# A change to a kernel

A Trainium2 kernel in raw Bass. Each change is traced through the code before it is run; then its result is given, and at the end why.

## The inputs

From the reference program:

~~~python
D_MODEL = 1024
BATCH = 1
SEQ = 256
DEPTH = 2
PLE_DIM = 256
N_EVEN = (DEPTH + 1) // 2
N_ODD = DEPTH // 2
DA_HEADS = 4
DA_HEAD_DIM = 64
DA_V_DIM = 2 * DA_HEAD_DIM
DA_QK_WIDTH = DA_HEADS * 2 * DA_HEAD_DIM
DA_WIDTH = DA_HEADS * DA_V_DIM
ROPE_THETA = 500000.0
ROT_DIM = DA_HEAD_DIM // 4
Q_BLOCK = 128
SC_WIDTH = 512
SC_WIDTH_CONV = 3
EVEN_IN_WIDTH = 3 * DA_QK_WIDTH // 2 * 2 // 2 * 0 + DA_QK_WIDTH * 2 + DA_WIDTH + 3 * SC_WIDTH
GM_WIDTH = D_MODEL
GM_GROUPS = 8
GM_GROUP_CH = GM_WIDTH // GM_GROUPS
GM_CHUNK = 128
D_FF = 2816
N_EXPERTS = 8
TOP_K = 2
MOE_BLOCK = 256
RMS_EPS = 1e-6
LN_EPS = 1e-5
HEAD_DIM = 64
D_MIX = D_MODEL
N_MIXERS = 4
N_GROUP_HEADS = D_MIX // (N_MIXERS * HEAD_DIM)
QB = 128
NEG = -1e30
TINY = 1e-30
BIG = 1e9
SWA_HEADS = N_GROUP_HEADS
SWA_KV_HEADS = 2
SWA_WINDOW = 128
MLA_HEADS = N_GROUP_HEADS
MLA_Q_RANK = 3 * D_MODEL // 16
MLA_KV_RANK = D_MODEL // 8
MLA_NOPE = 64
MLA_ROPE = 32
MLA_V = 64
ROPE_THETA_2 = 10000.0
NSA_CMP_LEN = 32
def setup_inputs(seed=0):
    out = dict(first_inputs(seed))
    for name, value in second_inputs(seed + 1).items():
        if name != "x":
            out[name + "_2"] = value
    return out
def setup_inputs(seed=0):
    import zlib
    import numpy as np
    out = dict(_drawn_inputs(seed))
    spreads = {}
    factors = {'ln_ple': 3.44,
     'c_ln_b': 4.944,
     'norm_mix_g_2': 8.0,
     'norm_mlp_g_2': 4.542,
     'b_ada_2': 2.674,
     'swa_sinks_2': 28.112,
     'mla_q_norm_g_2': 8.0,
     'mla_kv_norm_g_2': 8.0,
     'nsa_cmp_pos_k_2': 8.0,
     'nsa_cmp_pos_v_2': 31.15,
     'nsa_cmp_k_w1_2': 4.334,
     'nsa_cmp_k_w2_2': 4.198,
     'final_norm_g_2': 8.293}
    for name, (base, spread) in spreads.items():
        noise = np.random.default_rng([zlib.crc32(name.encode()), seed]).standard_normal(out[name].shape)
        drawn = base * np.exp(spread * noise) if base else spread * noise
        out[name] = jnp.asarray(drawn.astype(out[name].dtype))
    for name, factor in factors.items():
        out[name] = (out[name] * factor).astype(out[name].dtype)
    return out
~~~

## The kernel

This version passes the check below. Parts that the changes do not touch are left out, as marked.

~~~python
import math
from contextlib import ExitStack
import numpy as np
import concourse.bass as bass
from concourse import mybir
F32 = mybir.dt.float32
F32R = mybir.dt.float32r
I32 = mybir.dt.int32
U32 = mybir.dt.uint32
ALU = mybir.AluOpType
ACT = mybir.ActivationFunctionType
AX = mybir.AxisListType
P = 128
D = 1024
S = 256
KT = D // P
QB = S // P
BANK = 512
SLOT = 2048
# ... lines 20 to 25 stand in the diff
F2 = 4 * D
J2 = F2 // 256
# ... lines 28 to 44 left out
W_CIN = W_PLE0 + 5
W_COUT = W_CIN + 8
W_MOE = W_COUT + 4
W_PLE1 = W_MOE + 3 * J1 * NE
W_BLK = W_PLE1 + 5
B_ADA, B_IN, B_V, B_SMALL, B_CMP, B_OUT, B_MLP = 0, 24, 33, 35, 36, 38, 42
# ... lines 51 to 56 stand in the diff
               ("iota", 8), ("c", 8), ("bada", 64), ("mlag", 6), ("pos", 64), ("nsac", 2 * NCMP), ("ident", P),
               ("cmpw2", 2 * 192), ("before", P), ("slot", 2 * P), ("rot0", P), ("rotm", P), ("cosm", S), ("sinm", S),
# ... lines 59 to 75 left out
def build(nc, a, out):
    stream, consts, pos, lam_in, ln_rows, w_s, sinks, bada_rows, fin_row, x_in = (
        a[n] for n in ("stream", "consts", "pos", "lam", "ln_rows", "w_s", "sinks", "bada_rows", "fin_row", "x"))
    with ExitStack() as ctx:
        def sb(name, shape, dt=F32):
            return ctx.enter_context(nc.sbuf_tensor(name, shape, dt))
        def sem(name):
            return ctx.enter_context(nc.semaphore(name))
        ps = ctx.enter_context(nc.psum_tensor("ps", [P, 8, BANK], F32))
        ring = sb("ring", [P, RING, SLOT])
        w_hi = sb("w_hi", [P, PAIRS, HALF], F32R)
        w_lo = sb("w_lo", [P, PAIRS, HALF], F32R)
        x_hi = sb("x_hi", [P, KT, S], F32R)
        x_lo = sb("x_lo", [P, KT, S], F32R)
        h_hi = sb("h_hi", [P, 2, BANK], F32R)
        h_lo = sb("h_lo", [P, 2, BANK], F32R)
        resid = sb("resid", [P, QB, D])
        xT = sb("xT", [P, KT, S])
# ... lines 94 to 100 stand in the diff
        stat = sb("stat", [P, 16])
        neghalf = sb("neghalf", [P, 8])
        soft = sb("soft", [P, 4, 4, 4])
        csilu = sb("csilu", [P, KT])
# ... lines 105 to 119 left out
        place = sb("place", [P, QB, NE + 1])
        gate = sb("gate", [P, QB, NE + 1])
# ... lines 122 to 126 left out
        def col(name, a=0, n=None):
            lo, hi = COLS[name]
            return con[:, lo + a:(lo + a + n if n is not None else hi)]
        ident = col("ident")
# ... lines 131 to 140 left out
        selg = arena[:, 256:512].rearrange("p (b c) -> p b c", b=QB)
        selT = arena[:, 512:768].rearrange("p (b s) -> p b s", b=QB)
        y_rows = arena[:, 1024:2048]
        act_rows = arena[:, 2048:2560].rearrange("p (q n) -> p q n", q=2)
        hid_rows = arena[:, 2560:3072].rearrange("p (q n) -> p q n", q=2)
        zT = arena[:, 0:NT * S].rearrange("p (t s) -> p t s", s=S)
        v2 = arena[:, 4608:5632].rearrange("p (b n) -> p b n", b=QB)
# ... lines 148 to 165 stand in the diff
        hi_ready = sem("hi_ready")
        lo_ready = sem("lo_ready")
        half_done = sem("half_done")
# ... lines 169 to 182 left out
        normed_hi = sem("normed_hi")
        first_rows = sem("first_rows")
        squared = sem("squared")
        normed = sem("normed")
# ... lines 187 to 210 left out
        act_ready = sem("act_ready")
        hid_ready = sem("hid_ready")
# ... lines 213 to 223 left out
        class Pass:
            def __init__(self, name, chunk, landed, hi_ready, lo_ready, done, first_slot):
                self.chunk, self.landed, self.first = chunk, landed, first_slot
                self.hi_ready, self.lo_ready, self.done = hi_ready, lo_ready, done
                self.sel_ready = sem(name + "sel_ready")
                self.gather_ready = sem(name + "gather_ready")
                self.gathered = sem(name + "gathered")
                self.gathered_hi = sem(name + "gathered_hi")
                self.gathered_lo = sem(name + "gathered_lo")
                self.selT_ready = sem(name + "selT_ready")
                self.selT_kept = sem(name + "selT_kept")
                self.act_ready = sem(name + "act_ready")
                self.hid_ready = sem(name + "hid_ready")
                self.hidT_ready = sem(name + "hidT_ready")
                self.hidT_hi = sem(name + "hidT_hi")
                self.hidT_lo = sem(name + "hidT_lo")
                self.y_kept = sem(name + "y_kept")
                self.scattered = sem(name + "scattered")
                self.merged = sem(name + "merged")
        more_landed = [sem(f"more_landed{r}") for r in range(RING)]
        more_hi = sem("more_hi_ready")
        more_lo = sem("more_lo_ready")
# ... lines 246 to 261 left out
        gates_ready = sem("gates_ready")
# ... lines 263 to 273 stand in the diff
        def bc(ap, n):
            return ap.unsqueeze(2).broadcast_to([ap.shape[0], ap.shape[1], n])
        def rep(ap, n):
            return ap.unsqueeze(1).broadcast_to([ap.shape[0], n, ap.shape[1]])
        block = ctx.enter_context(nc.Block())
        @block.sync
        def _(sp):
            sp.dma_start(resid[:, :, :], x_in.rearrange("(b p) n -> p b n", p=P)).then_inc(resid_in, 16)
# ... lines 282 to 288 stand in the diff
                        sp.wait_ge(lo_ready, lap * (2 * RING) + 2 * (r + 1 - RING))
                        sp.dma_start(ring[:, r, :],
                                     stream[bass.ds(lap * RING + r, 1)].rearrange("a p n -> (a p) n"))\
                            .then_inc(landed[r], 16)
# ... lines 293 to 307 stand in the diff
                sp.dma_start(ring[:, n % RING, :], stream[n]).then_inc(landed[n % RING], 16)
            sp.wait_ge(resid_ready, 12)
            sp.dma_start(out.rearrange("(b p) n -> p b n", p=P), rows[:, :, :]).then_inc(out_done, 16)
            sp.wait_ge(out_done, 16)
        @block.tensor
# ... lines 313 to 319 stand in the diff
                return pe.matmul(out_, lhs[1], rhs[0], start=False, stop=stop)
            unsplit = [0]
            def rowsT(k):
                for n in range(4):
# ... lines 324 to 326 left out
                    for i in range(4):
# ... lines 328 to 335 stand in the diff
                    unsplit[0] = 0
            def feature_tile(m, b, i):
                w = half_slot(m, KT)
                for k in range(KT):
# ... lines 340 to 342 left out
                last.then_inc(half_done, 1)
# ... lines 344 to 349 left out
            def row_tile(m, lhs, b0, start, stop, blocks=QB, branch=False):
# ... lines 351 to 357 left out
                last.then_inc(half_done, 1)
# ... lines 359 to 363 left out
            def value_rows(n0):
                for k in range(KT):
# ... lines 366 to 370 left out
                    if k % 2:
                        last.then_inc(half_done, 1)
# ... lines 373 to 463 left out
            def up(n, banks, j, ready):
                if j >= 2:
                    pe.wait_ge(hid_ready, ready(j - 2))
                for s, b in enumerate(banks):
                    for i in range(2):
                        feature_tile(2 * (n + s) + i, b, i)
# ... lines 470 to 530 left out
            cat_transpose(8)
            pe.wait_ge(catT_kept, 6)
# ... lines 533 to 539 stand in the diff
                                     col("router", k * 8, 8), start=k == 0, stop=k == KT - 1)
            last.then_inc(logits_ready, 1)
            pe.wait_ge(member_ready, 1)
            pe.matmul(ps[:, 1, 0:8], col("before"), member[:, 0, :], start=True, stop=True)
            pe.matmul(ps[:, 1, 8:16], col("before"), member[:, 1, :], start=True, stop=False)
# ... lines 545 to 548 left out
            def gather(w, ready):
                pe.wait_ge(w.sel_ready, ready)
                for half_ in range(2):
                    for i in range(4):
                        f = 4 * half_ + i
                        for t in range(QB):
# ... lines 555 to 561 stand in the diff
                        expert(w, turn, x)
            def expert(w, turn_, x):
                def e(per, plus):
                    return turn_ * (2 * per) + (x * per + plus)
                pe.wait_ge(w.gathered_lo, e(2, 2))
# ... lines 567 to 578 stand in the diff
                    for i in range(2):
                        c = 256 * (j % 2) + i * P
                        last = pe.transpose(ps[:, 2, c:c + P], hid_rows[:, j % 2, i * P:(i + 1) * P], ident)
                    last.then_inc(w.hidT_ready, 1)
                def down(i, j):
                    pe.wait_ge(w.hidT_lo, e(J1, j + 1))
                    for kk in range(2):
# ... lines 586 to 590 left out
                        last.then_inc(w.done, 1)
                n = 0
                for j in range(J1 + 1):
                    if j < J1:
                        up(n, j % 2, 0)
                    if j == 1:
                        pe.wait_ge(w.merged, e(1, 1))
                    if j >= 1:
                        turn(j - 1)
                    if j == 2:
                        for t in range(QB):
# ... lines 602 to 608 stand in the diff
                        n += 1
                gather(w, e(1, 2))
                pe.wait_ge(w.selT_kept, e(1, 1))
                pe.wait_ge(w.y_kept, e(2, 2))
                for t in range(QB):
                    for h in range(2):
# ... lines 615 to 623 stand in the diff
                n0 = W_BLK + l * B_ALL
                pe.wait_ge(c_split, l + 1)
# ... lines 626 to 659 left out
                last.then_inc(half_done, 1)
# ... lines 661 to 670 left out
                for which in range(2):
# ... lines 672 to 678 left out
                    for h in range(2):
# ... lines 680 to 684 left out
                        last.then_inc(half_done, 1)
# ... lines 686 to 709 left out
        def _(dve):
            steps = [0]
            def link(ins):
# ... lines 713 to 728 stand in the diff
                return dve.tensor_tensor(lo, src, hi.bitcast(F32), ALU.subtract)
            roots = [0]
            def root(src, n, scale, eps):
                dve.tensor_scalar(stat[:, 0:n], src, scale, eps, ALU.mult, ALU.add).then_inc(root_asked, 1)
# ... lines 733 to 735 left out
            def norm_rows():
# ... lines 737 to 741 left out
                root(stat[:, 8:10], 2, 1.0 / D, RMS_EPS)
                for t in range(QB):
# ... lines 744 to 755 stand in the diff
                    h, t = b // 2, b % 2
                    dve.wait_ge(rowsT_ready, 4 * k + b + 1)
                    src = ps[:, 4 + b, :].rearrange("p (f s) -> p f s", f=4)
                    dst = xT[:, 4 * h:4 * h + 4, t * P:(t + 1) * P]
                    ins = dve.tensor_tensor(dst, src, bc(gain[:, 4 * h:4 * h + 4], P), ALU.mult)
                    if shift is not None:
# ... lines 762 to 770 stand in the diff
            def add_branch(end, gate=None):
                split_to(2 * end + PAIRS - 1)
                ahead[0] = 2 * end + PAIRS
                branches[0] += 1
                for t in range(QB):
                    if t == 0:
                        dve.wait_ge(first_rows, branches[0])
                    else:
                        dve.wait_ge(half_done, 2 * end)
# ... lines 780 to 878 left out
            def keep_cat(count, before, gain=None):
                for n in range(count):
# ... lines 881 to 884 left out
                    hi = x_hi[at].bitcast(F32)
# ... lines 886 to 994 left out
            def split_ple(layer):
                split(h_hi[:, 0, :], h_lo[:, 0, :], col("ple", 2 * S * layer, 2 * S)).then_inc(ple_split, 1)
# ... lines 997 to 1011 left out
            for t in range(QB):
# ... lines 1013 to 1015 left out
                dve.tensor_tensor(v_rows[:, t, :], v_rows[:, t, :], ln_b, ALU.add).then_inc(vn_ready, 1)
            for t in range(QB):
                for half in range(2):
                    dve.wait_ge(spatial_ready, 2 * t + half + 1)
                    for i in range(4):
                        g = 4 * half + i
                        ins = dve.scalar_tensor_tensor(out=rows[:, t, g * P:(g + 1) * P],
                                                       in0=ps[:, 2 * t + half, i * P:(i + 1) * P],
                                                       scalar=col("bs", g, 1), in1=u_rows[:, t, g * P:(g + 1) * P],
                                                       op0=ALU.add, op1=ALU.mult)
            ins.then_inc(heads_ready, 1)
# ... lines 1027 to 1033 stand in the diff
                link(dve.max(top[:, t, :], logit[:, t, :]))
                link(dve.max_index(topi[:, t, :], top[:, t, :], logit[:, t, :]))
                link(dve.tensor_copy(route[:, t, 0, :], topi[:, t, :]))
                ins = dve.tensor_tensor(route[:, t, 1, 0:1], top[:, t, 1:2], top[:, t, 0:1], ALU.subtract)
# ... lines 1038 to 1065 left out
            link(dve.tensor_scalar(member[:, :, :], member[:, :, :], -1000.0, 1000.0, ALU.mult, ALU.add))
            dve.tensor_tensor(place[:, :, 0:NE], place[:, :, 0:NE], member[:, :, :], ALU.add).then_inc(routed, 1)
# ... lines 1068 to 1080 stand in the diff
                                      ps[:, 6 + h, :].rearrange("p (f c) -> p f c", f=4),
                                      bc(gain(4)[:, 4 * h:4 * h + 4], P), ALU.mult).then_inc(w.gathered, 1)
# ... lines 1083 to 1091 stand in the diff
                with dve.Fori(0, NE // 2) as turn:
                    at = [0]
                    for x in range(2):
                        expert(w, turn, x, at)
            def expert(w, turn, x, at):
                def e(per, plus):
                    return turn * (2 * per) + (x * per + plus)
                def ahead(halves):
                    for m in range(at[0], min(x * EH + halves + PAIRS, BODY)):
                        dve.wait_ge(w.hi_ready, turn * BODY + (2 * w.first + m + 1))
                        a = m % 2 * HALF
                        dve.tensor_tensor(w_lo[:, m % PAIRS, :], ring[:, m // 2 % RING, a:a + HALF],
                                          w_hi[:, m % PAIRS, :].bitcast(F32), ALU.subtract).then_inc(w.lo_ready, 1)
                        at[0] = m + 1
                def lo(j):
                    dve.wait_ge(w.hidT_hi, e(J1, j + 1))
                    c = 256 * (j % 2)
                    dve.tensor_tensor(h_lo[:, j % 2, 0:256], ps[:, 2, c:c + 256], h_hi[:, j % 2, 0:256].bitcast(F32),
                                      ALU.subtract).then_inc(w.hidT_lo, 1)
                for j in range(J1):
# ... lines 1112 to 1115 left out
                    dve.wait_ge(w.act_ready, e(J1, j + 1))
                    dve.tensor_tensor(hid_rows[:, j % 2, :], act_rows[:, j % 2, :], ps[:, j % 2, 256:512], ALU.mult)\
                        .then_inc(w.hid_ready, 1)
                    if j == 3:
                        dve.wait_ge(w.selT_ready, e(1, 1))
# ... lines 1121 to 1124 left out
                take(w, [e(2, 3), e(2, 4)])
                for t in range(QB):
                    dve.wait_ge(w.scattered, e(2, t + 1))
# ... lines 1128 to 1137 stand in the diff
            split_ple(1)
            norm(5, gain(5))
            slots_done(W_PLE1 + 5)
# ... lines 1141 to 1150 left out
            for l in range(2):
                n0 = W_BLK + l * B_ALL
                for part in range(4):
                    slots_done(n0 + B_ADA + 4 * (part + 1))
                    for h in range(2):
# ... lines 1156 to 1161 left out
                        dve.tensor_reduce(ada[:, c:c + 4], ff[:, 2, :].rearrange("p (f s) -> p f s", f=4), AX.X,
                                          ALU.add).then_inc(ada_taken, 1)
# ... lines 1164 to 1242 left out
        def _(act):
            steps = [0]
            def link(ins):
# ... lines 1246 to 1263 stand in the diff
                if norms[0]:
                    act.wait_ge(resid_ready, norms[0])
                act.activation(rows[:, 1, :], resid[:, 1, :], ACT.Square, accum_out=stat[:, 9:10]).then_inc(squared, 1)
                norms[0] += 1
            def norm_hi(k):
                square_rows()
                for b in range(4):
                    h, t = b // 2, b % 2
                    act.wait_ge(gained, 4 * k + b + 1)
                    at = slice(None), slice(4 * h, 4 * h + 4), slice(t * P, (t + 1) * P)
                    act.activation(x_hi[at], xT[at], ACT.Copy).then_inc(normed_hi, 1)
# ... lines 1275 to 1283 left out
            act.activation(csilu[:, :], col("c"), ACT.Silu).then_inc(csilu_ready, 1)
            def keep_tiles(dst, count, n0, first=0):
                for s in range(first, count):
                    slots_done(n0 + s + 1)
                    act.activation(dst[:, 2 * s:2 * s + 2, :].rearrange("p a s -> p (a s)"),
                                   ps[:, s % 4, :], ACT.Copy).then_inc(projT_kept, 1)
# ... lines 1290 to 1320 left out
            def keep_cat(count, before, gain=None):
                for n in range(count):
                    act.wait_ge(catT_ready, before + n + 1)
                    t, half = (n, 0) if count == 2 else (n // 2, n % 2)
                    act.activation(x_hi[:, 4 * half:4 * half + 4, t * P:(t + 1) * P],
                                   ps[:, 4 + 2 * t + half, :].rearrange("p (f s) -> p f s", f=4),
                                   ACT.Copy, scale=1.0 if gain is None else gain).then_inc(catT_hi, 1)
            def activations(j, done, func, paired):
                slots_done(done)
                act.activation(acth[:, j % 2, :], ps[:, (2 if paired else 1) * (j % 2), :], func)\
                    .then_inc(act_ready, 1)
# ... lines 1332 to 1342 left out
            act.activation(v1.rearrange("p b n -> p (b n)"), bank(4, 2), ACT.Copy).then_inc(vrows_kept, 1)
# ... lines 1344 to 1360 left out
            norm_hi(3)
            for part, dst in enumerate((u_rows, v_rows)):
                slots_done(W_CIN + 4 * part + 4)
                for b in range(4):
# ... lines 1365 to 1381 stand in the diff
                    for x in range(2):
                        expert(w, turn, x, at)
            def expert(w, turn, x, at):
                def e(per, plus):
                    return turn * (2 * per) + (x * per + plus)
                def ahead(halves):
                    for m in range(at[0], min(x * EH + halves + PAIRS, BODY)):
                        n, a = m // 2, m % 2 * HALF
                        act.wait_ge(w.landed[n % RING],
                                    turn * (16 * (BODY // 2 // RING)) + 16 * (w.first // RING + n // RING + 1))
                        if m >= PAIRS:
                            act.wait_ge(w.done, turn * BODY + (2 * w.first + m + 1 - PAIRS))
                        act.activation(w_hi[:, m % PAIRS, :], ring[:, n % RING, a:a + HALF], ACT.Copy)\
                            .then_inc(w.hi_ready, 1)
                        at[0] = m + 1
                def done(halves):
                    ahead(halves)
                    act.wait_ge(w.done, turn * BODY + (2 * w.first + x * EH + halves))
                ahead(0)
                def hi(j):
                    act.wait_ge(w.hidT_ready, e(J1, j + 1))
                    c = 256 * (j % 2)
                    act.activation(h_hi[:, j % 2, 0:256], ps[:, 2, c:c + 256], ACT.Copy).then_inc(w.hidT_hi, 1)
                for j in range(J1):
# ... lines 1406 to 1409 left out
                    act.activation(act_rows[:, j % 2, :], ps[:, j % 2, 0:256], ACT.Silu).then_inc(w.act_ready, 1)
                    if j == 2:
                        act.wait_ge(w.selT_ready, e(1, 1))
                        act.activation(selT.rearrange("p b s -> p (b s)"), ps[:, 3, 0:256], ACT.Copy)\
                            .then_inc(w.selT_kept, 1)
                ahead(EH - 2)
                hi(J1 - 1)
                done(EH)
                for h in range(2):
# ... lines 1419 to 1429 stand in the diff
            square_rows()
            for l in range(2):
# ... lines 1432 to 1442 left out
                act.activation(flat0[:, 0:2 * S], flat0[:, 0:2 * S], ACT.Sqrt).then_inc(latroot_ready, 1)
# ... lines 1444 to 1448 left out
                act.activation(v2.rearrange("p b n -> p (b n)"), bank(4, 2), ACT.Copy).then_inc(vrows_kept, 1)
# ... lines 1450 to 1452 left out
                act.activation(vm.rearrange("p b n -> p (b n)"), bank(6), ACT.Copy).then_inc(mlaheads_kept, 1)
# ... lines 1454 to 1458 left out
                act.activation(vcmp[0:NCMP, :], ps[0:NCMP, 7, 64:128], ACT.Copy).then_inc(cmp_kept, 1)
# ... lines 1460 to 1480 left out
                pool.tensor_tensor(stat[:, 0:w], stat[:, 0:w], neghalf[:, 0:w], ALU.pow).then_inc(root_ready, 1)
# ... lines 1482 to 1489 stand in the diff
def row_slots(w):
    return [row_tiles(w[j:j + 256], 2) for j in range(0, w.shape[0], 256)]
def swiglu_slots(w1, w3, w2, up_slots):
    a, b, c = up_slots(w1), up_slots(w3), row_slots(w2)
    out = []
    for j in range(J1 + 1):
        if j < J1:
# ... lines 1497 to 1502 stand in the diff
    slots = []
    w = np.asarray(i["a_w_in"])[0]
    slots += tile_slots(w[:, 0:1024]) + tile_slots(w[:, 1536:3072])
# ... lines 1506 to 1508 left out
    slots += swiglu_slots(*(np.asarray(i[n])[0] for n in ("ffn_w1", "ffn_w3", "ffn_w2")), tile_slots)
    pg, pp = np.asarray(i["ple_gate"]), np.asarray(i["ple_proj"])
    slots += row_slots(pg[0]) + row_slots(pp[0])
    w = np.asarray(i["c_w_in"])[0]
# ... lines 1513 to 1520 stand in the diff
        sh1, sc1, g1, sh2, sc2, g2 = (w[:, n * D:(n + 1) * D] for n in range(6))
        for part in (sh1, sc1, sh2, sc2, g1, g2):
            slots += row_slots(part)
# ... lines 1524 to 1562 left out
    stream = np.stack(slots)
# ... lines 1564 to 1652 left out
~~~

## The check

Each version is built for the chip and then run in the instruction-level simulator with its race detector on. The run must end, and the outputs must be finite and agree with the reference within bounds. A version can fail by a data race, a semaphore race, a deadlock, NaN or inf, wrong values, a read of memory that it has not written, or a refusal by the build. The simulator fills memory that was never written with NaN and refuses most reads of bytes that still belong to an earlier tile.

## Change 1, to the kernel above

~~~diff
--- before.py
+++ after.py
@@ -20,6 +20,7 @@
 HALF = SLOT // 2
 RING = 6
 PAIRS = 3
+MOE_PAIRS = 4
 F1 = 2816
 NE = 8
 J1 = F1 // 256
@@ -51,6 +52,33 @@
 B_ALL = B_MLP + 2 * J2
 SLOTS = W_BLK + 2 * B_ALL
 LATENT_SLOTS = 6
+def buffers_of_halves():
+    moe = range(2 * W_MOE, 2 * W_PLE1)
+    buffer = [(m - moe.start) % MOE_PAIRS if m in moe else m % PAIRS for m in range(2 * SLOTS)]
+    held, before = {}, []
+    for m, b in enumerate(buffer):
+        before.append(held.get(b, -1))
+        held[b] = m
+    return buffer, before
+BUFFER, BEFORE = buffers_of_halves()
+def reach(done):
+    m = done
+    while m < 2 * SLOTS and BEFORE[m] < done:
+        m += 1
+    return m
+STEPS = NE * J1
+def up_slot(s):
+    return W_MOE + (3 * s - 1 if s else 0)
+def down_slot(s):
+    return W_MOE + (3 * s + 4 if s < STEPS - 1 else 3 * s + 2)
+def slots_by_expert():
+    out = []
+    for e in range(NE):
+        for j in range(J1 + 1):
+            s = e * J1 + j
+            out += [up_slot(s), up_slot(s) + 1] if j < J1 else []
+            out += [down_slot(s - 1)] if j >= 1 else []
+    return out
 COLS = {}
 _at = 0
 for _n, _w in [("gain", 80), ("subln", 1), ("conv", 12), ("invf", 1), ("bs", 8), ("router", 64),
@@ -94,7 +122,6 @@
         rows = sb("rows", [P, QB, D])
         ff = sb("ff", [P, 3, BANK])
         arena = sb("arena", [P, 8192])
-        score = sb("score", [P, 2, 4, S + 1])
         grow = sb("grow", [P, 2, D])
         con = sb("con", [P, NCOLS])
         ones = sb("ones", [P, P])
@@ -148,18 +175,25 @@
         qm = arena[:, 5632:6656].rearrange("p (h s) -> p h s", h=4)
         km = arena[:, 6656:7680].rearrange("p (h s) -> p h s", h=4)
         vm = arena[:, 7680:8192].rearrange("p (b n) -> p b n", b=QB)
-        flat0 = score[:, 0].rearrange("p a b -> p (a b)")
-        flat1 = score[:, 1].rearrange("p a b -> p (a b)")
-        blk = flat1[:, 0:512].rearrange("p (v l n) -> p v l n", v=2, n=16)
         blk_hi, blk_lo = (v[:, :, :].rearrange("p q n -> p (q n)")[:, 0:512]
                           .rearrange("p (v l n) -> p v l n", v=2, n=16) for v in (h_hi, h_lo))
         acth = ff[:, 0:2]
         top_at = (nc.sbuf_usable_end - 2 * 4 * KT * P) // 64 * 64
-        assert nc.sbuf_base <= top_at, (nc.sbuf_base, top_at)
+        score_at = (top_at - 4 * 2 * 4 * (S + 1)) // 64 * 64
+        assert nc.sbuf_base <= score_at, (nc.sbuf_base, score_at)
+        score = nc.alloc_sbuf_tensor_at("score", [P, 2, 4, S + 1], F32, offset=score_at)
+        w_hi3 = nc.alloc_sbuf_tensor_at("w_hi3", [P, HALF], F32R, offset=score_at)
+        w_lo3 = nc.alloc_sbuf_tensor_at("w_lo3", [P, HALF], F32R, offset=score_at + 4 * HALF)
         probT = nc.alloc_sbuf_tensor_at("probT", [P, 2, 8, P], F32, offset=top_at)
         c_hi = nc.alloc_sbuf_tensor_at("c_hi", [P, KT, P], F32R, offset=top_at)
         c_lo = nc.alloc_sbuf_tensor_at("c_lo", [P, KT, P], F32R, offset=top_at + 4 * KT * P)
         lat_hi, lat_lo = (v[:, 0:6, :].rearrange("p (v a) n -> p v (a n)", a=2) for v in (c_hi, c_lo))
+        flat0 = score[:, 0].rearrange("p a b -> p (a b)")
+        flat1 = score[:, 1].rearrange("p a b -> p (a b)")
+        blk = flat1[:, 0:512].rearrange("p (v l n) -> p v l n", v=2, n=16)
+        def half_buffer(m):
+            b = BUFFER[m]
+            return (w_hi[:, b, :], w_lo[:, b, :]) if b < PAIRS else (w_hi3[:, :], w_lo3[:, :])
         def bank(b, n=1):
             return ps[:, b:b + n, :].rearrange("p b n -> p (b n)")
         landed = [sem(f"landed{r}") for r in range(RING)]
@@ -263,11 +297,11 @@
         dve_step = sem("dve_step")
         act_step = sem("act_step")
         pool_step = sem("pool_step")
-        first_pass = Pass("moe_", 0, landed, hi_ready, lo_ready, half_done, W_MOE)
+        moe = Pass("moe_", 0, landed, hi_ready, lo_ready, half_done, W_MOE)
         second_pass = Pass("more_", 1, more_landed, more_hi, more_lo, more_done, 0)
         EH = 2 * 3 * J1
         BODY = 2 * EH
-        assert BODY // 2 % RING == 0 and BODY % PAIRS == 0 and W_MOE % RING == 0 and 2 * W_MOE % PAIRS == 0
+        assert BODY // 2 % RING == 0 and BODY % PAIRS == 0 and W_MOE % RING == 0
         def overflowing(eng):
             eng.wait_ge(routed, 1)
             return eng.value_load(most_i[0:1, 0:1], min_val=0, max_val=S) > P
@@ -282,7 +316,7 @@
             for r in range(RING):
                 sp.dma_start(ring[:, r, :], stream[r]).then_inc(landed[r], 16)
             laps = SLOTS // RING
-            moe0, moe1 = W_MOE // RING, (W_MOE + 3 * J1 * NE) // RING
+            moe1 = (W_MOE + 3 * J1 * NE) // RING
             def laps_of(start, end):
                 with sp.Fori(start, end) as lap:
                     for r in range(RING):
@@ -293,15 +327,11 @@
             laps_of(1, moe1)
             with sp.If(overflowing(sp)):
                 sp.wait_ge(lo_ready, 2 * moe1 * RING)
-                for r in range(RING):
-                    sp.dma_start(ring[:, r, :], stream[W_MOE + r]).then_inc(more_landed[r], 16)
-                with sp.Fori(1, moe1 - moe0) as lap:
-                    for r in range(RING):
-                        sp.wait_ge(more_lo, lap * (2 * RING) + 2 * (r + 1 - RING))
-                        sp.dma_start(ring[:, r, :],
-                                     stream[bass.ds(lap * RING + (W_MOE + r), 1)].rearrange("a p n -> (a p) n"))\
-                            .then_inc(more_landed[r], 16)
-                sp.wait_ge(more_lo, 2 * (moe1 - moe0) * RING)
+                for i, n in enumerate(slots_by_expert()):
+                    if i >= RING:
+                        sp.wait_ge(more_lo, 2 * (i + 1 - RING))
+                    sp.dma_start(ring[:, i % RING, :], stream[n]).then_inc(more_landed[i % RING], 16)
+                sp.wait_ge(more_lo, 2 * len(slots_by_expert()))
             laps_of(moe1, laps)
             for n in range(laps * RING, SLOTS):
                 sp.wait_ge(lo_ready, 2 * (n + 1 - RING))
@@ -313,7 +343,7 @@
         def _(pe):
             def half_slot(m, shape):
                 pe.wait_ge(lo_ready, m + 1)
-                return [w[:, m % PAIRS, :].rearrange("p (k n) -> p k n", k=shape) for w in (w_hi, w_lo)]
+                return [w.rearrange("p (k n) -> p k n", k=shape) for w in half_buffer(m)]
             def product(out_, lhs, rhs, start, stop):
                 pe.matmul(out_, lhs[0], rhs[0], start=start, stop=False)
                 pe.matmul(out_, lhs[0], rhs[1], start=False, stop=False)
@@ -328,8 +358,10 @@
                         f = slice((4 * h + i) * P, (4 * h + i + 1) * P)
                         last = pe.transpose(ps[:, 4 + n, i * P:(i + 1) * P], rows[:, t, f], ident)
                     last.then_inc(rowsT_ready, 1)
-                pe.wait_ge(normed, 4 * k + 2)
-                unsplit[0] = 4 * k + 4
+                if k == 4:
+                    return
+                pe.wait_ge(normed, 4 * (k - (k > 4)) + 2)
+                unsplit[0] = 4 * (k - (k > 4)) + 4
             def x_tile(k):
                 if k == KT // 2 and unsplit[0]:
                     pe.wait_ge(normed, unsplit[0])
@@ -533,7 +565,6 @@
             row_product(W_COUT, 4, branch=True)
             rowsT(4)
             pe.wait_ge(gained, 20)
-            unsplit[0] = 0
             for t in range(QB):
                 for k in range(KT):
                     last = pe.matmul(ps[:, 0, t * 8:(t + 1) * 8], xT[:, k, t * P:(t + 1) * P],
@@ -555,7 +586,67 @@
                             last = pe.matmul(ps[:, 6 + half_, i * P:(i + 1) * P], rows[:, t, f * P:(f + 1) * P],
                                              sel[:, t, :], start=t == 0, stop=t == 1)
                     last.then_inc(w.gather_ready, 1)
-            def experts(w):
+            def moe_up(m, k0, s, c0):
+                w = half_slot(m, 2)
+                for i in range(2):
+                    k = k0 + i
+                    last = product(ps[:, s % 2, :], [v[:, k, c0:c0 + P] for v in (x_hi, x_lo)],
+                                   [v[:, i, :] for v in w], k == 0, k == KT - 1)
+                last.then_inc(half_done, 1)
+            def moe_turn(s):
+                pe.wait_ge(moe.hid_ready, s + 1)
+                for i in range(2):
+                    c = 256 * (s % 2) + i * P
+                    last = pe.transpose(ps[:, 2, c:c + P], hid_rows[:, s % 2, i * P:(i + 1) * P], ident)
+                last.then_inc(moe.hidT_ready, 1)
+            def moe_down(s):
+                e, j = s // J1, s % J1
+                pe.wait_ge(moe.hidT_lo, s + 1)
+                if j == 0 and e >= 1:
+                    pe.wait_ge(moe.y_kept, 2 * e)
+                for kk in range(2):
+                    w = half_slot(2 * down_slot(s) + kk, 1)
+                    for h in range(2):
+                        last = product(ps[:, 4 + h, :], [v[:, s % 2, kk * P:(kk + 1) * P] for v in (h_hi, h_lo)],
+                                       [v[:, 0, h * BANK:(h + 1) * BANK] for v in w],
+                                       j == 0 and kk == 0, j == J1 - 1 and kk == 1)
+                    last.then_inc(half_done, 1)
+            def moe_scatter(e, t):
+                if t == 0:
+                    pe.wait_ge(moe.selT_kept, e + 1)
+                    if e >= 1:
+                        pe.wait_ge(moe.merged, 2 * e)
+                else:
+                    pe.wait_ge(moe.merged, 2 * e + 1)
+                for h in range(2):
+                    last = pe.matmul(ps[:, 6 + h, :], selT[:, t, :], y_rows[:, h * BANK:(h + 1) * BANK],
+                                     start=True, stop=True)
+                last.then_inc(moe.scattered, 1)
+            def moe_step(s):
+                e, j = s // J1, s % J1
+                n, c0 = up_slot(s), P * (e % 2)
+                if j == 0:
+                    pe.wait_ge(moe.gathered_lo, 2 * e + 2)
+                if s >= 2:
+                    pe.wait_ge(moe.hid_ready, s - 1)
+                for h in range(2):
+                    moe_up(2 * n + h, 2 * h, s, c0)
+                if s >= 1:
+                    moe_turn(s - 1)
+                if e >= 1 and j in (2, 3):
+                    moe_scatter(e - 1, j - 2)
+                if j == 5:
+                    for t in range(QB):
+                        last = pe.transpose(ps[:, 3, t * P:(t + 1) * P], selg[:, t, :], ident)
+                    last.then_inc(moe.selT_ready, 1)
+                if j == 7 and e + 1 < NE:
+                    pe.wait_ge(moe.merged, 2 * e)
+                    gather(moe, e + 2)
+                for h in range(2):
+                    moe_up(2 * (n + 1) + h, 4 + 2 * h, s, c0)
+                if s >= 1:
+                    moe_down(s - 1)
+            def more_experts(w):
                 gather(w, 1)
                 with pe.Fori(0, NE // 2) as turn:
                     for x in range(2):
@@ -567,12 +658,13 @@
                 def weights(i, k):
                     pe.wait_ge(w.lo_ready, turn_ * BODY + (2 * w.first + x * EH + i + 1))
                     return [v[:, (x * EH + i) % PAIRS, :].rearrange("p (k n) -> p k n", k=k) for v in (w_hi, w_lo)]
-                def up(i, b, c):
+                def up(i, b, k0):
                     for h in range(2):
-                        m = weights(2 * i + h, 4)
-                        for k in range(4):
-                            last = product(ps[:, b, c:c + 256], [v[:, 4 * h + k, 0:P] for v in (x_hi, x_lo)],
-                                           [v[:, k, :] for v in m], h == 0 and k == 0, h == 1 and k == 3)
+                        m = weights(2 * i + h, 2)
+                        for k in range(2):
+                            kk = k0 + 2 * h + k
+                            last = product(ps[:, b, :], [v[:, kk, 0:P] for v in (x_hi, x_lo)],
+                                           [v[:, k, :] for v in m], kk == 0, kk == KT - 1)
                         last.then_inc(w.done, 1)
                 def turn(j):
                     pe.wait_ge(w.hid_ready, e(J1, j + 1))
@@ -602,7 +694,7 @@
                             last = pe.transpose(ps[:, 3, t * P:(t + 1) * P], selg[:, t, :], ident)
                         last.then_inc(w.selT_ready, 1)
                     if j < J1:
-                        up(n + 1, j % 2, 256)
+                        up(n + 1, j % 2, 4)
                         n += 2
                     if j >= 1:
                         down(n, j - 1)
@@ -615,9 +707,16 @@
                         last = pe.matmul(ps[:, (4, 2)[t] + h, :], selT[:, t, :], y_rows[:, h * BANK:(h + 1) * BANK],
                                          start=True, stop=True)
                     last.then_inc(w.scattered, 1)
-            experts(first_pass)
+            gather(moe, 1)
+            for s in range(STEPS):
+                moe_step(s)
+            moe_turn(STEPS - 1)
+            moe_down(STEPS - 1)
+            pe.wait_ge(moe.y_kept, 2 * NE)
+            for t in range(QB):
+                moe_scatter(NE - 1, t)
             with pe.If(overflowing(pe)):
-                experts(second_pass)
+                more_experts(second_pass)
             rowsT(5)
             ple(1, W_PLE1)
             for l in range(2):
@@ -713,16 +812,17 @@
                 steps[0] += 1
                 ins.then_inc(dve_step, 1)
                 dve.wait_ge(dve_step, steps[0])
-            split_at, split_end = [0], [2 * W_MOE]
+            split_at, split_end = [0], [2 * W_PLE1]
             def split_to(m_end):
                 for m in range(split_at[0], min(m_end, split_end[0])):
                     dve.wait_ge(hi_ready, m + 1)
                     a = m % 2 * HALF
-                    dve.tensor_tensor(w_lo[:, m % PAIRS, :], ring[:, m // 2 % RING, a:a + HALF],
-                                      w_hi[:, m % PAIRS, :].bitcast(F32), ALU.subtract).then_inc(lo_ready, 1)
+                    hi, lo = half_buffer(m)
+                    dve.tensor_tensor(lo, ring[:, m // 2 % RING, a:a + HALF], hi.bitcast(F32), ALU.subtract)\
+                        .then_inc(lo_ready, 1)
                     split_at[0] = m + 1
             def slots_done(n):
-                split_to(2 * n + PAIRS)
+                split_to(reach(2 * n))
                 dve.wait_ge(half_done, 2 * n)
             def split(hi, lo, src):
                 link(dve.tensor_copy(hi, src))
@@ -744,12 +844,12 @@
                     dve.tensor_scalar(rows[:, t, :], resid[:, t, :], stat[:, t:t + 1], None, ALU.mult)\
                         .then_inc(rows_scaled, 1)
             ahead = [0]
-            def norm(k, gain, shift=None):
+            def norm(k, gain, shift=None, splits=True):
                 norm_rows()
                 split_to(ahead[0])
                 def lo(b):
                     h, t = b // 2, b % 2
-                    dve.wait_ge(normed_hi, 4 * k + b + 1)
+                    dve.wait_ge(normed_hi, 4 * (k - (k > 4)) + b + 1)
                     at = slice(None), slice(4 * h, 4 * h + 4), slice(t * P, (t + 1) * P)
                     dve.tensor_tensor(x_lo[at], xT[at], x_hi[at].bitcast(F32), ALU.subtract).then_inc(normed, 1)
                 for b in range(4):
@@ -762,9 +862,10 @@
                         link(ins)
                         ins = dve.tensor_tensor(dst, dst, bc(shift[:, 4 * h:4 * h + 4], P), ALU.add)
                     ins.then_inc(gained, 1)
-                    if b >= 1:
+                    if b >= 1 and splits:
                         lo(b - 1)
-                lo(3)
+                if splits:
+                    lo(3)
             def gain(k):
                 return col("gain", 8 * k, 8)
             branches = [0]
@@ -1027,7 +1128,7 @@
             keep_cat(4, 2)
             add_branch(W_COUT + 4)
             dve.wait_ge(resid_ready, 4)
-            norm(4, gain(4))
+            norm(4, gain(4), splits=False)
             dve.wait_ge(logits_ready, 1)
             link(dve.tensor_copy(logit[:, :, :].rearrange("p b e -> p (b e)"), ps[:, 0, 0:16]))
             for t in range(QB):
@@ -1068,13 +1169,13 @@
             dve.wait_ge(routed, 1)
             def select(w, n):
                 rank = col("slot", w.chunk * P, P)
+                e = slice(n, n + 1) if isinstance(n, int) else bass.ds(n, 1)
                 for t in range(QB):
-                    pl = place[:, t, bass.ds(n, 1)]
+                    pl = place[:, t, e]
                     dve.tensor_scalar(sel[:, t, :], rank, pl, None, ALU.is_equal)
-                    ins = dve.tensor_scalar(selg[:, t, :], rank, pl, gate[:, t, bass.ds(n, 1)],
-                                            ALU.is_equal, ALU.mult)
+                    ins = dve.tensor_scalar(selg[:, t, :], rank, pl, gate[:, t, e], ALU.is_equal, ALU.mult)
                 ins.then_inc(w.sel_ready, 1)
-            def take(w, counts):
+            def take(w, counts, c0=0):
                 for h in range(2):
                     dve.wait_ge(w.gather_ready, counts[h])
                     dve.tensor_tensor(xT[:, 4 * h:4 * h + 4, 0:P],
@@ -1083,9 +1184,33 @@
                 for h in range(2):
                     dve.wait_ge(w.gathered_hi, counts[h])
                     f = slice(4 * h, 4 * h + 4)
-                    dve.tensor_tensor(x_lo[:, f, 0:P], xT[:, f, 0:P], x_hi[:, f, 0:P].bitcast(F32), ALU.subtract)\
-                        .then_inc(w.gathered_lo, 1)
-            def experts(w):
+                    dve.tensor_tensor(x_lo[:, f, c0:c0 + P], xT[:, f, 0:P], x_hi[:, f, c0:c0 + P].bitcast(F32),
+                                      ALU.subtract).then_inc(w.gathered_lo, 1)
+            def moe_lo(s):
+                dve.wait_ge(moe.hidT_hi, s + 1)
+                c = 256 * (s % 2)
+                dve.tensor_tensor(h_lo[:, s % 2, 0:256], ps[:, 2, c:c + 256], h_hi[:, s % 2, 0:256].bitcast(F32),
+                                  ALU.subtract).then_inc(moe.hidT_lo, 1)
+            def moe_merge(e, t):
+                dve.wait_ge(moe.scattered, 2 * e + t + 1)
+                dve.tensor_tensor(resid[:, t, :], resid[:, t, :], bank(6, 2), ALU.add).then_inc(moe.merged, 1)
+            def moe_step(s):
+                e, j = s // J1, s % J1
+                n = up_slot(s)
+                if s >= 1:
+                    split_to(reach(2 * (n + 1)))
+                    moe_lo(s - 1)
+                split_to(reach(2 * (n + 2)))
+                dve.wait_ge(moe.act_ready, s + 1)
+                dve.tensor_tensor(hid_rows[:, s % 2, :], act_rows[:, s % 2, :], ps[:, s % 2, 256:512], ALU.mult)                    .then_inc(moe.hid_ready, 1)
+                if e >= 1 and j in (2, 3):
+                    moe_merge(e - 1, j - 2)
+                if j == 6 and e + 1 < NE:
+                    dve.wait_ge(moe.selT_ready, e + 1)
+                    select(moe, e + 1)
+                if j == 8 and e + 1 < NE:
+                    take(moe, [2 * e + 3, 2 * e + 4], P * ((e + 1) % 2))
+            def more_experts(w):
                 select(w, 0)
                 take(w, [1, 2])
                 dve.memset(most[:, 2:3], 0.0).then_inc(w.merged, 1)
@@ -1128,10 +1253,19 @@
                     ins = dve.tensor_tensor(resid[:, t, :], resid[:, t, :], bank((4, 2)[t], 2), ALU.add)
                 ins.then_inc(w.merged, 1)
                 dve.wait_ge(w.merged, e(1, 2))
-            experts(first_pass)
+            select(moe, 0)
+            take(moe, [1, 2])
+            for s in range(STEPS):
+                moe_step(s)
+            split_to(reach(2 * down_slot(STEPS - 1)))
+            moe_lo(STEPS - 1)
+            split_to(2 * W_PLE1)
+            for t in range(QB):
+                moe_merge(NE - 1, t)
+            dve.wait_ge(moe.merged, 2 * NE)
             with dve.If(overflowing(dve)):
-                experts(second_pass)
-            split_at[0], split_end[0] = 2 * W_PLE1, 2 * SLOTS
+                more_experts(second_pass)
+            split_end[0] = 2 * SLOTS
             split_to(2 * W_PLE1 + PAIRS)
             dve.memset(most[:, 1:2], 0.0).then_inc(resid_ready, 1)
             dve.wait_ge(resid_ready, 5)
@@ -1246,18 +1380,17 @@
                 steps[0] += 1
                 ins.then_inc(act_step, 1)
                 act.wait_ge(act_step, steps[0])
-            split_at, split_end = [0], [2 * W_MOE]
+            split_at, split_end = [0], [2 * W_PLE1]
             def split_to(m_end):
                 for m in range(split_at[0], min(m_end, split_end[0])):
                     n, a = m // 2, m % 2 * HALF
                     act.wait_ge(landed[n % RING], 16 * (n // RING + 1))
-                    if m >= PAIRS:
-                        act.wait_ge(half_done, m + 1 - PAIRS)
-                    act.activation(w_hi[:, m % PAIRS, :], ring[:, n % RING, a:a + HALF], ACT.Copy)\
-                        .then_inc(hi_ready, 1)
+                    if BEFORE[m] >= 0:
+                        act.wait_ge(half_done, BEFORE[m] + 1)
+                    act.activation(half_buffer(m)[0], ring[:, n % RING, a:a + HALF], ACT.Copy).then_inc(hi_ready, 1)
                     split_at[0] = m + 1
             def slots_done(n):
-                split_to(2 * n + PAIRS)
+                split_to(reach(2 * n))
                 act.wait_ge(half_done, 2 * n)
             norms = [0]
             def square_rows():
@@ -1365,17 +1498,40 @@
                     act.activation(dst[:, b // 2, (b % 2) * BANK:(b % 2 + 1) * BANK], ps[:, 4 * part + b, :], ACT.Gelu)\
                         .then_inc(gelu_done, 1)
             keep_cat(4, 2)
-            split_to(2 * (W_COUT + 4))
-            norm_hi(4)
+            split_to(2 * (W_COUT + 4) + PAIRS)
+            square_rows()
             act.wait_ge(route_asked, 1)
             for t in range(QB):
                 act.activation(route[:, t, 1, 1:2], route[:, t, 1, 0:1], ACT.Exp).then_inc(route_exp, 1)
-            def take(w, counts):
+            def take(w, counts, c0=0):
                 for h in range(2):
                     act.wait_ge(w.gathered, counts[h])
                     f = slice(4 * h, 4 * h + 4)
-                    act.activation(x_hi[:, f, 0:P], xT[:, f, 0:P], ACT.Copy).then_inc(w.gathered_hi, 1)
-            def experts(w):
+                    act.activation(x_hi[:, f, c0:c0 + P], xT[:, f, 0:P], ACT.Copy).then_inc(w.gathered_hi, 1)
+            def moe_hi(s):
+                act.wait_ge(moe.hidT_ready, s + 1)
+                c = 256 * (s % 2)
+                act.activation(h_hi[:, s % 2, 0:256], ps[:, 2, c:c + 256], ACT.Copy).then_inc(moe.hidT_hi, 1)
+            def keep_y(e):
+                slots_done(down_slot(e * J1 + J1 - 1) + 1)
+                for h in range(2):
+                    act.activation(y_rows[:, h * BANK:(h + 1) * BANK], ps[:, 4 + h, :], ACT.Copy)                        .then_inc(moe.y_kept, 1)
+            def moe_step(s):
+                e, j = s // J1, s % J1
+                n = up_slot(s)
+                if j == 1 and e >= 1:
+                    keep_y(e - 1)
+                if s >= 1:
+                    split_to(reach(2 * (n + 1)))
+                    moe_hi(s - 1)
+                slots_done(n + 2)
+                act.activation(act_rows[:, s % 2, :], ps[:, s % 2, 0:256], ACT.Silu).then_inc(moe.act_ready, 1)
+                if j == 5:
+                    act.wait_ge(moe.selT_ready, e + 1)
+                    act.activation(selT.rearrange("p b s -> p (b s)"), ps[:, 3, 0:256], ACT.Copy)                        .then_inc(moe.selT_kept, 1)
+                if j == 8 and e + 1 < NE:
+                    take(moe, [2 * e + 3, 2 * e + 4], P * ((e + 1) % 2))
+            def more_experts(w):
                 take(w, [1, 2])
                 with act.Fori(0, NE // 2) as turn:
                     at = [0]
@@ -1419,11 +1575,16 @@
                     act.activation(y_rows[:, h * BANK:(h + 1) * BANK], ps[:, 4 + h, :], ACT.Copy)\
                         .then_inc(w.y_kept, 1)
                 take(w, [e(2, 3), e(2, 4)])
-            experts(first_pass)
+            take(moe, [1, 2])
+            for s in range(STEPS):
+                moe_step(s)
+            split_to(reach(2 * down_slot(STEPS - 1)))
+            moe_hi(STEPS - 1)
+            keep_y(NE - 1)
             with act.If(overflowing(act)):
-                experts(second_pass)
+                more_experts(second_pass)
             act.dma_start(ln_g, fin_row[0].partition_broadcast(P)).then_inc(fin_in, 16)
-            split_at[0], split_end[0] = 2 * W_PLE1, 2 * SLOTS
+            split_end[0] = 2 * SLOTS
             split_to(2 * W_PLE1 + PAIRS)
             norm_hi(5)
             ple(1)
@@ -1482,8 +1643,6 @@
 def row_tiles(w, k):
     n = w.shape[-1]
     return np.ascontiguousarray(w.reshape(k, P, n).transpose(1, 0, 2)).reshape(P, k * n)
-def column_slots(w):
-    return [row_tiles(w[:, j:j + 256], KT) for j in range(0, w.shape[1], 256)]
 def tile_slots(w):
     return [np.concatenate([row_tiles(w[:, j + a:j + a + P], KT) for a in (0, P)], 1)
             for j in range(0, w.shape[1], 2 * P)]
@@ -1497,6 +1656,12 @@
             out += [a[j], b[j]]
         if j >= 1:
             out.append(c[j - 1])
+    return out
+def expert_ups(w1, w3):
+    out = []
+    for j in range(J1):
+        both = np.concatenate([w[:, 256 * j:256 * (j + 1)] for w in (w1, w3)], 1)
+        out.append([row_tiles(both[0:512], 4), row_tiles(both[512:1024], 4)])
     return out
 def lay_out(i):
     f = np.float32
@@ -1513,8 +1678,13 @@
     slots += row_slots(w[:, 0:1024]) + row_slots(w[:, 1024:2048])
     slots += row_slots(np.asarray(i["c_w_out"])[0])
     m1, m3, m2 = (np.asarray(i[n])[0] for n in ("moe_w1", "moe_w3", "moe_w2"))
+    ups, downs = [], []
     for e in range(NE):
-        slots += swiglu_slots(m1[e], m3[e], m2[e], column_slots)
+        ups += expert_ups(m1[e], m3[e])
+        downs += row_slots(m2[e])
+    for s in range(STEPS + 1):
+        slots += ups[s] if s < STEPS else []
+        slots += [downs[s - 1]] if s >= 1 else []
     slots += row_slots(pg[1]) + row_slots(pp[1])
     for l in range(2):
         w = np.asarray(i["w_ada_2"])[l]
~~~

### Trace

1. Inventory.
 - Constants: `MOE_PAIRS = 4`, tables `BUFFER`/`BEFORE`, `reach`, `up_slot`, `down_slot`, `slots_by_expert`.
 - Allocation: `score` moves to `score_at`; `w_hi3`/`w_lo3` alias it.
 - SP: the overflow pass loads in per-expert order.
 - PE: `rowsT(4)` returns early; the `normed` index shifts after k=4; there are static `moe_*` steps on banks 0/1 (up), 2 (turn), 3 (selT), 4/5 (down) and 6/7 (gather, scatter); the overflow `up` changes shape.
 - DVE and ACT: splits run straight through MoE; there is static `moe_step`, `take` with `c0`, and no x split in norm 4.
 - Host: up slots hold w1|w3 by rows; the order is pipelined across experts.

2. Slot order. `up_slot` gives relative 0, 2, 5, ..., 260 for s=0, 1, 2, ..., 87. `down_slot` gives 4, 7, ..., 262 for s=0, 1, ..., 86, and 263 for s=87. PE consumes 0,1 | 2,3,4 | 5,6,7 | ... | 260,261,262 | 263. The host loop `for s in range(STEPS + 1)` emits the same sequence, 264 slots in all. `half_done` therefore still counts halves in m order.

3. Does each half hold what PE multiplies? `both[0:512]` tiled by 4 is [P, 4*512], and one half is two k rows of 512. PE calls `moe_up(2 * n + h, 2 * h, ...)` for k 0..3, then `4 + 2 * h` for k 4..7. Start is at k=0 and stop at k=7. Columns 0:256 are w1 (Silu) and 256:512 are w3 (mult). The output is 512 fp32, one bank. Down halves are [P,1,1024], cut into two 512 outputs. Shapes and values agree.

4. Buffer boundaries. Let M=2*W_MOE. The old assertion gave M%3=0 and no slot count moved. Halves M..M+2 use buffers 0..2 with BEFORE M-3..M-1. M+3 is buffer 3 with BEFORE -1, and M+4 has BEFORE M. So `reach(M)`=M+4, while `reach(M-2)`=M+1. At the end, M+528 is divisible by 3 relative to M, so buffers 0..2 follow with BEFORE M+524..M+526, and M+531 follows M+528. `half_done >= BEFORE[m] + 1` is exact because of step 2.

5. May M+3 be written without a wait while it lies on `score`? ACT's early split ends at `2 * (W_COUT + 4) + PAIRS`, that is m=M+2. M+3 comes only in step 0, after `take(moe, [1, 2])`. That take waits for `gathered`, itself behind DVE routing and PE gather. Earlier attention readers of `score` precede W_COUT work that ACT has waited for. Later `score` uses are in the blocks, after `half_done` reached 2*W_PLE1. Bytes: 2*4096=8192 within 8224, so `probT` is not touched.

6. Space: 8224 bytes leave the stacked allocations and return below `top_at`, so growth is only rounding under 64 bytes plus allocator padding. The total cannot be formed from the printed lines. The fixed-offset overlap style is already used by `probT` and `c_hi`. The `flat0`/`blk` names are now defined after `score`; omitted lines before that cannot be checked.

7. Can the split lookahead deadlock? In step s, ACT and DVE split to `reach(2*(n+1))`, which needs only the first up slot done. PE can finish that slot because the preceding reach supplied its halves, and it waits for `hid_ready` s-1 and, at j=0, for `gathered_lo` 2e+2. PE then turns s-1, needing `hid_ready` s from the previous DVE step. ACT does `moe_hi`, DVE `moe_lo`. PE's second slot is halves 2n+2 and 2n+3, already split since reach adds four. ACT's `slots_done(n + 2)` then clears and DVE's mult follows. For s=0, lo up to M+3 is ready, and M+3 itself comes from both engines' `reach(M+4)`, whose first item has no unmet wait. For s=87, reach(M+524)=M+528. The tail down reads M+526 and M+527, both split already. No cycle appears.

8. Expert hand-over, e=0. PE at j=5 gives `selT_ready` 1, ACT keeps selT, and DVE at j=6 selects expert 1 (`sel_ready` 2). PE at j=7 gathers with `ready` e+2=2 and merged 0, giving `gather_ready` 4. DVE at j=8 takes [3,4] into columns 128:256. PE at expert 1, j=0 waits `gathered_lo` 4. `sel` was last read by the earlier gather, already waited for; `selg` was read by the transposes under `selT_ready`. For e=6, select gives 8, gather 16, gathered_lo 16. For e=7, no further take is issued.

9. Are banks 6/7 safe? Scatter(e-1,0) at j=2 follows `gathered_lo`, so gather's readers are done. Scatter t=1 waits merged 2(e-1)+1. Gather at j=7 waits merged 2e. The tail needs merged 14, then 15, and DVE waits for 16. Resid's same-engine read after write is covered through PE's merged wait and DVE's `scattered` wait, and the Trainium skill page "VectorE: DVE Perf Modes" names a semaphore as one thing that makes a same-engine read after write safe.

10. Banks 4/5: expert e-1's last down is in expert e, j=0. ACT `keep_y(e - 1)` at j=1 waits exactly 2*up_slot(s). PE's first new down, also in j=1, waits `y_kept` 2e. ACT reaches keep_y before anything that needs that down. `y_rows` is rewritten after the old scatter, behind `half_done`. selT is rewritten at j=5, after scatters at j=2,3.

11. Banks 0/1 and 2. Up bank s%2 is reused after `hid_ready` s-1, and DVE reads after `act_ready`, so ACT and DVE never overlap there. Bank 2 needs whole-bank care, since the Trainium skill page "PSUM — Partial Sum Buffer" says disjoint columns still collide. Turn s-1 is read by ACT, then DVE after `hidT_hi`. The next turn comes after `moe_down(s - 1)` waits `hidT_lo` s. h_hi's reuse by ACT is behind `half_done` 2*down_slot(s-2), past down s-3.

12. Norm 4 removal. `rowsT(4)` still increments `rowsT_ready` four times and DVE still increments `gained`, so `gained` 20 holds. `normed` and `normed_hi` lose four, and k=5 uses 16 as base on both DVE and PE. `square_rows` still counts the norm. `unsplit` was cleared by `x_tile` earlier and is not set by the early return. Nothing in MoE reads the unsplit x: take rewrites x_hi and x_lo first. Before that, PE's `logits_ready` frees xT.

13. Before MoE, DVE `add_branch` splits to M+2 and thus needs ACT hi for M+1, whose BEFORE is M-2, not the final half. PE finishes, ACT then passes M+2, and norm splits to M+3. No circular wait arises.

14. Overflow pass. `slots_by_expert` gives 8*33=264 entries in order up, up, [up, up, down]..., down, matching the old consumer. The ring waits `2*(i+1-RING)` fit 11 loads per ring slot per turn. `up(n, j % 2, 0)` and `up(n + 1, j % 2, 4)` match the two half-shapes. The old `most` memset increment remains only for this pass's `merged`; the first pass's waits no longer count it. Afterwards `split_at` stands at 2*W_PLE1 on both engines by clipping.

15. Weighing. No fault was found. The riskiest new access is ACT's unguarded first write to `w_hi3` over `score`, closed by `act.wait_ge(w.gathered, counts[h])` in take. Remaining risk sits in omitted uses of `score`, `normed` or allocation slack. The forecast is that the version should pass.

Verdict before the run: it passes the check (chance of passing: 84 in 100).

### Result

The version passed the check. It also gave the right result on a Trainium2 chip.

## Why change 1 passed

A near version deadlocked:

~~~text
DeadlockException: Deadlock detected!
simulate(): machine quiescent with 61 timeline(s) still parked — deadlock:
  core 0 I-15496: parked on SemWait { wait: SyncWait { sync_type: semaphore, id: 106, ant_name: Some("hi_ready"), wait_mode: sem_ge_imm, wait_value: Some(133), wait_reg: None }, receive_overhead_ns: 7 }
  core 0 I-20181: parked on SemWait { wait: SyncWait { sync_type: semaphore, id: 150, ant_name: Some("resid_ready"), wait_mode: sem_ge_imm, wait_value: Some(4), wait_reg: None }, receive_overhead_ns: 8 }
[cut]
~~~

From that version to this one:

~~~diff
--- before.py
+++ after.py
@@ -1499,5 +1499,5 @@
                         .then_inc(gelu_done, 1)
             keep_cat(4, 2)
-            split_to(2 * (W_COUT + 4))
+            split_to(2 * (W_COUT + 4) + PAIRS)
             square_rows()
             act.wait_ge(route_asked, 1)
~~~

The easiest place to break is the hand-over into the expert slots, where 2 * (W_COUT + 4) is M = 2 * W_MOE. The old kernel clipped both engines there with `split_end = [0], [2 * W_MOE]`; the change moves that end to `2 * W_PLE1`. DVE's `add_branch` calls `split_to(2 * end + PAIRS - 1)`, no longer clipped. It waits on `hi_ready` for halves M and M+1 before it adds the branch and raises `resid_ready`.

The near version's ACT stopped at `split_to(2 * (W_COUT + 4))`, M halves, then entered `square_rows()`, which waits on `resid_ready`. The message shows both waits: `hi_ready` at 133 and `resid_ready` at 4. The first fits half M with M = 132, so W_MOE = 66, likely, since the full constants are not printed. The engines of the two timelines are likely DVE and ACT; the message does not name them.

With `+ PAIRS`, ACT also copies M, M+1 and M+2 before `square_rows()`. Their `half_done` waits are M-2, M-1 and M. PE reaches M using low halves that DVE splits earlier, so nothing is circular. The following `norm` splits to M+3, also covered. The rule comes from the code: one engine must not wait for a half that the other makes only after a wait for a count that the first raises after its own wait.

The trace in hindsight. The forecast was right. Step 13 decided it: `add_branch` splits to M+2 and needs half M+1, "whose BEFORE is M-2, not the final half", and ACT passes M+2 once PE finishes. The ACT line that allows this is cited in step 5, as the end of the early split, but its necessity, with the `resid_ready` wait on the other side, was not spelled out. The result settles the doubt in step 6, that the space total cannot be formed, and step 15's remark on omitted uses of `score` and `normed`, for this input. Those steps, and step 5's claim on earlier `score` readers, rested on left-out lines. Whether the run took the overflow branch checked in step 14 is not shown.

To carry over. When a change removes a clip that stopped two engines' lookahead at the same index, recount how far each one runs ahead before its next cross-wait. Before the producer waits for a count of that consumer, it must issue every half that the consumer waits for before raising that count.
